# A change to a kernel

A Trainium2 kernel in raw Bass. Each change is traced through the code before it is run; then its result is given, and at the end why.

## The inputs

From the reference program:

~~~python
D_MODEL = 1024
BATCH = 1
SEQ = 256
DEPTH = 2
MEM_TOKENS = 256
GRID_W = 64
A_HEADS = 4
A_HEAD_DIM = D_MODEL // 8
A_WIDTH = A_HEADS * A_HEAD_DIM
A_CONV = 5
A_CHUNK = 128
B_HEADS = 8
B_HEAD_DIM = D_MODEL // 16
B_WIDTH = B_HEADS * B_HEAD_DIM
NA_ROWS = 8
NA_COLS = 16
C_HEADS = 8
C_HEAD_DIM = D_MODEL // 16
C_WIDTH = C_HEADS * 2 * C_HEAD_DIM
Q_BLOCK = 128
X_HEADS = 4
X_HEAD_DIM = D_MODEL // X_HEADS
FFN_HIDDEN = -(-8 * D_MODEL // (3 * 256)) * 256
ROPE_THETA = 10000.0
LN_EPS = 1e-5
DEEPNORM_ALPHA = (2 * DEPTH) ** 0.25
DEEPNORM_BETA = (8 * DEPTH) ** -0.25
N_EVEN = (DEPTH + 1) // 2
N_ODD = DEPTH // 2
EVEN_IN = 4 * A_WIDTH + 4 * A_HEADS + 3 * B_WIDTH
STATE_NEG = -1e30
CTX_LEN = 256
HEAD_DIM = 64
GROUP_W = D_MODEL // 4
N_HEADS = GROUP_W // HEAD_DIM
N_KV_HEADS = N_HEADS // 2
GQ = N_HEADS // N_KV_HEADS
KV_W = N_KV_HEADS * HEAD_DIM
IN_W = 5 * GROUP_W + 2 * (GROUP_W + 2 * KV_W)
SHORT_CONV = 3
CONF_CONV = 31
WINDOW = 128
N_EXPERTS = 16
EPS = 1e-6
def setup_inputs(seed=0):
    out = dict(first_inputs(seed))
    for name, value in second_inputs(seed + 1).items():
        if name != "x":
            out[name + "_2"] = value
    return out
def setup_inputs(seed=0):
    import zlib
    import numpy as np
    out = dict(_drawn_inputs(seed))
    spreads = {}
    factors = {'even_rpb': 8.0,
     'odd_lambda': 7.376,
     'odd_subln_g': 7.491,
     'ada_b_2': 3.68,
     'norm1_g_2': 8.0,
     'norm2_g_2': 45.183,
     'conv_b_b_2': 64.0,
     'conv_ln_g_2': 200.0,
     'conv_ln_b_2': 200.0,
     'sink_2': 8.0,
     'q_norm_g_2': 189.024,
     'k_norm_g_2': 64.0,
     'final_g_2': 200.0,
     'conv_b_w_2': 3.478}
    for name, (base, spread) in spreads.items():
        noise = np.random.default_rng([zlib.crc32(name.encode()), seed]).standard_normal(out[name].shape)
        drawn = base * np.exp(spread * noise) if base else spread * noise
        out[name] = __import__('jax').numpy.asarray(drawn.astype(out[name].dtype))
    for name, factor in factors.items():
        out[name] = (out[name] * factor).astype(out[name].dtype)
    return out
~~~

## The kernel

This version passes the check below. Parts that the changes do not touch are left out, as marked.

~~~python
import math
from contextlib import ExitStack
import numpy as np
import concourse.bass as bass
from concourse import mybir
F32 = mybir.dt.float32
F32R = mybir.dt.float32r
ALU = mybir.AluOpType
ACT = mybir.ActivationFunctionType
AX = mybir.AxisListType
P = 128
D = 1024
# ... lines 13 to 21 left out
C_HEADS = 8
# ... lines 23 to 38 left out
UK, UN = 4, 512
RING = 12
MEM_HI, X_HI, HI_AT, HI_SLOTS, RAW_AT, RAW_SLOTS = 0, 1, 2, 4, 6, 6
# ... lines 42 to 56 left out
EVENTS = ("const_in", "ident_in", "cols_in", "gate_b_in", "gate_w_in", "sink_in", "x_in", "mem_in", "ctx_in", "nab_in", "ln_row_in", "final_row_in", "xT", "proj",
          "var", "rstd", "x_ready", "x2", "conv", "silu", "gate_abs", "gate_exp", "gate_ln1", "gate_ln",
          "gate_rows", "gate_cols", "decay", "decay_exp", "nmax", "probs", "probs_exp",
          "probsT", "oT", "rope_out", "sq", "rms", "hid", "lam_in", "lam_sums", "lam_exps", "zero", "ssq", "sc_silu",
          "mods_rows", "mods", "diag", "gates_bc", "u_in", "uconv", "u_norm", "yb", "xhat", "hT", "aff_exp", "w_hi", "w_lo", "xT_hi", "y_hi", "y_lo", "h_full", "h_hi", "gate_w_hi",
          "aff", "top", "out_dma", "ab_in", "logit_max", "router_in", "gbc_free", "u_in2", "uvar", "ssq2", "short", "ssq_act")
def weight_plan(w):
    units = []
    def block(key, mat, n0, n1, kc=KC):
        m = mat.rearrange("(c p) n -> p c n", p=P)
        for h in range(0, kc, UK):
            units.append((key + (h // UK,), m[:, h:min(h + UK, kc), n0:n1]))
    def matrix(key, mat, kc=KC):
# ... lines 70 to 75 stand in the diff
    matrix(("even_out",), w["even_w_out"][0])
    for layer in range(DEPTH):
        if layer == 1:
            matrix(("odd_in",), w["odd_w_in"][0])
# ... lines 80 to 95 stand in the diff
            block(("in2", layer, b), w["w_in_2"][layer], n0, n1)
        matrix(("out2", layer), w["w_out_2"][layer])
        units.append((("experts", layer), None))
    return units
def experts_per_group(layer):
    return 2 if layer == 0 else 4
def moe_units(layer):
# ... lines 103 to 113 left out
    def mark(self, kind, key, n=1):
        self.count[kind] = self.count.get(kind, 0) + n
        assert (kind, key) not in self.seen, (kind, key)
# ... lines 117 to 119 left out
def build(nc, w, out, table, stop=None):
    marks = Marks(table)
    units = weight_plan(w)
    first2 = [key[0] for key, _ in units].index("in2")
    split_units = [u for u in range(first2) if units[u][0][0] != "ada"]
    place = {u: i for i, u in enumerate(split_units)}
    unit_at, n = {}, 0
    for key, _ in units:
        unit_at[key] = n
        n += 1 if key[0] != "experts" else len(moe_units(key[1])) * (NE // experts_per_group(key[1]))
    with ExitStack() as ctx:
# ... lines 131 to 138 left out
        ring, ring_r = both("ring", [P, RING, UK, UN])
# ... lines 140 to 200 left out
        dvar = area(6144, C_HEADS, SEQ)
# ... lines 202 to 219 left out
        mods_rows = [con("mlmask")[:, 256:768], con("sel4")]
# ... lines 221 to 245 left out
        raw_in = [sem(f"raw_in{i}") for i in range(RAW_SLOTS)]
# ... lines 247 to 250 left out
        def signal(kind, key, n=1):
            marks.mark(kind, key, n)
            return S[kind], n
        def after(kind, key):
            return S[kind], marks.value(kind, key)
        def slot_of(u):
            if u < first2:
                return RAW_AT + u % RAW_SLOTS, raw_in[u % RAW_SLOTS], 16 * (u // RAW_SLOTS + 1)
            v = u - first2
            return v % RING, ring_in[v % RING], 16 * (v // RING + 1)
        def hi_of(u):
            return ring_r[:, HI_AT + place[u] % HI_SLOTS]
# ... lines 263 to 266 left out
        def full(key):
            b, n = fills[key]
            return bank_full[b], n
        def freed(key):
            return bank_free[fills[key][0]], 1
        def bank_of(key):
            return bank[fills[key][0]]
# ... lines 274 to 292 left out
        def block2_units(layer):
            us = []
            for s in range(2 if layer == 0 else 1):
                for kind in range(2):
                    for h in range(N_HEADS):
                        kv = h // 2
                        tok = [0, SEQ] if s == 0 else [SEQ]
                        us.append(unit(f"mix{layer}", len(us), [half(qk, 4 * kind + h // 2, h % 2, SEQ * s)],
# ... lines 301 to 305 left out
            return us
# ... lines 307 to 312 left out
        def mem_units(layer):
            return [unit(f"mem{layer}", h, [qT[:, 2 * h, :], qT[:, 2 * h + 1, :]],
                         [[kT[:, 2 * h, :], kT[:, 2 * h + 1, :]]], X_HD ** -0.5,
                         [v_rows[:, kb, X_HD * h:X_HD * h + X_HD] for kb in range(2)],
                         [(y1T[:, 2 * h, :], 0), (y1T[:, 2 * h + 1, :], 0)], parts=[(x_hi[:, c], y1_lo[:, c]) for c in (2 * h, 2 * h + 1)]) for h in range(X_HEADS)]
        @block.tensor
        def _(pe):
            def open_bank(key, b):
                fills[key] = (b, filled[b] + 1)
                if filled[b]:
                    pe.wait_ge(bank_free[b], filled[b])
                filled[b] += 1
                return bank[b]
            dense = [0]
            def dense_bank(key):
                dense[0] += 1
                return open_bank(key, dense[0] % 4)
            def weights(key):
                slot, loaded, n = slot_of(unit_at[key])
                pe.wait_ge(loaded, n)
                return ring[:, slot]
            def w_block(key, kc=KC):
                halves = [weights(key + (h,)) for h in range(-(-kc // UK))]
                return lambda c: halves[c // UK][:, c % UK]
# ... lines 337 to 340 left out
            def read(key, n):
                for h in range(n):
                    last_reader[unit_at[key + (h,)]] = last_fill[0]
            def split_weights(key, h):
                u = unit_at[key + (h,)]
# ... lines 346 to 352 left out
            def half_through(key, h, mm):
                halves_read[0] += 1
                last_reader[unit_at[key + (h,)]] = (half_read, halves_read[0])
                mm.then_inc(half_read, 1)
            def project_T(key, src, width=512):
                out_banks = [dense_bank(key + ("out", j)) for j in range(width // 256)]
                last_out[key] = key + ("out", len(out_banks) - 1)
                for h in range(2):
                    hi, lo = split_weights(key, h)
                    for j, b in enumerate(out_banks):
                        for m in range(2):
                            c0 = (2 * j + m) * P
                            for c in range(UK):
                                mm = passes(b[:, SEQ * m:SEQ * m + SEQ], (hi[:, c, c0:c0 + P], lo[:, c, c0:c0 + P]), src(UK * h + c),
                                            h == m == c == 0, h == m == 1 and c == UK - 1)
# ... lines 368 to 371 left out
                last_reader[unit_at[key + (1,)]] = last_fill[0]
            def project_rows(key, src, kc=KC):
                out_banks = [dense_bank(key + ("out", t)) for t in range(T2)]
                last_out[key] = key + ("out", T2 - 1)
                for h in range(-(-kc // UK)):
                    hi, lo = split_weights(key, h)
                    for t, b in enumerate(out_banks):
                        for c in range(UK * h, min(UK * h + UK, kc)):
                            mm = passes(b[:, :], tuple(v[:, t * P:t * P + P] for v in src(c)), (hi[:, c - UK * h], lo[:, c - UK * h]),
# ... lines 381 to 385 left out
                last_reader[unit_at[key + (h,)]] = last_fill[0]
            def project_rows2(key, src, tiles):
                wb = w_block(key)
                for t in tiles:
                    b = dense_bank(key + ("out", t))
# ... lines 391 to 394 left out
            def to_T(key, rows, tiles):
                for t in tiles:
                    for h in range(2):
                        b = dense_bank(key + (t, h))
# ... lines 399 to 407 left out
            def scores(u):
                parts = 1 if u["keys"] == 256 else 2
                for part in range(parts):
                    b = open_bank(("s",) + u["key"] + (part,), 4 + u["n"] % 2 if parts == 1 else (4, 2)[u["n"] % 2] + part)
# ... lines 412 to 419 left out
            def turn(u):
                pe.wait_ge(*after("probs", u["key"]))
                pr = probs_of(u)
                for part in range(u["keys"] // 256):
                    key = ("pT",) + u["key"] + (part,)
                    b = open_bank(key, 6)
# ... lines 426 to 430 left out
            def values(u):
                pe.wait_ge(*after("probsT", u["key"]))
                b = open_bank(("o",) + u["key"], 7)
# ... lines 434 to 440 left out
            def attend(us, score=scores):
                for u in us[:2]:
                    score(u)
                for i in range(len(us) + 1):
                    if i < len(us):
                        turn(us[i])
                    if i + 2 < len(us):
                        score(us[i + 2])
                    if i:
                        values(us[i - 1])
# ... lines 451 to 460 left out
            for kind in range(2):
                g = dense_bank(("gates", kind))
# ... lines 463 to 471 left out
            g = open_bank(("gate_cols",), 7)
# ... lines 473 to 481 left out
            for h in range(A_HEADS):
                if h == 0:
                    pe.wait_ge(*after("const_in", 0))
                b = open_bank(("cb", h), 6)
# ... lines 486 to 491 left out
                b = open_bank(("s", "ml", h, 0), 4 + h % 2)
# ... lines 493 to 501 left out
            attend(na_units)
            pe.wait_ge(*after("oT", ("na", B_HEADS - 1)))
            def out_proj(key, kc=KC, src=y_parts):
                for nb in range(2):
                    project_rows(key + (nb,), src, kc)
            def norm_T(i):
                for t in range(T2):
                    pe.wait_ge(*after("x_ready", (i, t)))
# ... lines 510 to 516 stand in the diff
                        mm = pe.matmul(b[32 * j:32 * j + 32, :], scT[:, UK * h + k, :], ws[j][:, k],
                                       start=(h == 0 and k == 0), stop=(h == 1 and k == UK - 1))
                if h == 0:
                    half_through(("ada", l, g, 0), 3, mm)
                else:
                    mm.then_inc(*filled_now(key))
                for j in range(4):
                    last_reader[unit_at[key + (h, j)]] = last_fill[0] if h else (half_read, halves_read[0])
            def ada_T(l, g):
                pe.wait_ge(*after("mods_rows", (l, g)))
                b = dense_bank(("modsT", l, g))
                for q in range(4):
                    mm = pe.transpose(b[:, P * q:P * q + P], mods_rows[g % 2][:, P * q:P * q + P], ident)
                mm.then_inc(*filled_now(("modsT", l, g)))
            out_proj(("even_out",))
            for layer in range(DEPTH):
                if layer == 1:
                    pe.wait_ge(*after("xT", (2, T2 - 1, 1)))
                    for b in range(4):
                        project_T(("odd_in", b), x_parts)
                        for j in range(2):
                            for m in range(2):
                                c = 4 * b + 2 * j + m
                                pe.wait_ge(*after("proj", ("raw", c)))
                                r = open_bank(("rot", c), 4 + c % 2)
# ... lines 542 to 547 left out
                    def diff_scores(u):
                        for m in range(2):
                            h = u["n"]
                            b = open_bank(("s",) + u["key"] + (m,), (4, 2)[h % 2] + m)
# ... lines 552 to 555 left out
                    def square_sums(u):
                        pe.wait_ge(*after("ssq", u["n"]))
                        b = open_bank(("ss", u["n"]), u["n"] % 2)
# ... lines 559 to 574 left out
                if layer == 0:
                    pe.wait_ge(*after("xT", ("mem", T2 - 1, 1)))
                for b in range(2):
                    project_T(("mem_kv", layer, b), m_parts)
                for b in range(2, 4):
                    project_rows(("mem_kv", layer, b), m_parts)
                norm_T(n0)
                pe.wait_ge(*after("xT", (n0, T2 - 1, 1)))
# ... lines 583 to 589 stand in the diff
                pe.wait_ge(*after("xT", (n0 + 1, T2 - 1, 1)))
                for b in range(-(-FFN // UN)):
# ... lines 592 to 602 stand in the diff
                if layer == 0:
                    norm_T(n0 + 2)
            if stop:
                return
            for layer in range(DEPTH):
                seqs = 2 if layer == 0 else 1
                n_tok = SEQ * seqs
                tiles = range(2 * seqs)
                def gate_rows_of(kind):
                    for s in range(seqs):
                        pe.wait_ge(*after("diag", (layer, kind, s)))
                        for h in range(2):
                            b = dense_bank(("gbc", layer, kind, s, h))
                            pe.matmul(b[:, :], con("ones"), diag[:, 4 * h:4 * h + 4, :].rearrange("p a b -> p (a b)"),
                                      start=True, stop=True).then_inc(*filled_now(("gbc", layer, kind, s, h)))
                def hidden_T(kind, ts, use=None):
                    for t in ts:
                        pe.wait_ge(*after("xhat", (layer, kind, t)))
                    for c in range(KC):
                        b = dense_bank(("h", layer, kind, c))
# ... lines 623 to 634 left out
                def chunk(name, wb, at):
                    b = dense_bank(("c", layer, name))
# ... lines 637 to 639 left out
                def keys(name, wb, at):
                    for kv in range(2):
                        b = dense_bank(("c", layer, f"{name}{kv}"))
# ... lines 643 to 647 left out
                def values2(name, wb, at):
                    b = dense_bank(("c", layer, name))
# ... lines 650 to 654 left out
                def square_sums2(names):
                    for name in names:
# ... lines 657 to 659 left out
                        b = open_bank(("qss", layer, name), 4 + i)
                        pe.matmul(b[:, 0:n], con("blk64"), sq[:, i, 0:n], start=True, stop=True).then_inc(*filled_now(("qss", layer, name)))
                def rotations(names):
                    for name in names:
                        pe.wait_ge(*(after("proj", ("qk", layer, name)) if name[0] == "c" else after("rms", ("qk", layer, name))))
                        b = open_bank(("rot2", layer, name), 6 + int(name[2]))
# ... lines 666 to 688 left out
                for tp in range(seqs):
                    b = dense_bank(("u", layer, tp))
# ... lines 691 to 696 left out
                for c in range(2):
                    b = dense_bank(("ub", layer, c))
# ... lines 699 to 703 left out
                us = block2_units(layer)
                attend(us)
                pe.wait_ge(*after("oT", us[-1]["key"]))
# ... lines 707 to 710 left out
                logits = open_bank(("logits", layer), 6)
# ... lines 712 to 720 left out
                b = dense_bank(("affT", layer))
# ... lines 722 to 725 left out
                b = dense_bank(("posT", layer))
# ... lines 727 to 731 left out
                u0, U = unit_at[("experts", layer)] - first2, len(order)
# ... lines 733 to 736 left out
                with pe.Fori(0, NE // G) as i:
# ... lines 738 to 750 left out
                    def product(bi, dst, src):
                        for h in range(2):
# ... lines 753 to 755 left out
                            for c in range(UK):
                                for j in range(G):
                                    k = (2 * bi + h) * G + j
                                    mm = pe.matmul(dst[W * j:W * j + W, :], src[:, UK * h + c, W * j:W * j + W],
                                                   ring[:, (u0 + k) % RING, c, :], start=(h == 0 and c == 0),
                                                   stop=(h == 1 and c == UK - 1))
# ... lines 762 to 786 left out
        def _(sp):
            sp.dma_start(const[:, 0:P], w["consts"][:, 0:P]).then_inc(*signal("ident_in", 0, 16))
            sp.dma_start(x[:, 0:2, :], w["x"][0].rearrange("(t p) d -> p t d", p=P)).then_inc(*signal("x_in", 0, 16))
            def slot_before(u):
                if u < first2:
                    return u - RAW_SLOTS if u >= RAW_SLOTS else None
# ... lines 793 to 795 left out
                if slot >= RAW_AT:
                    return max(b for b in range(first2) if RAW_AT + b % RAW_SLOTS == slot)
                if slot >= HI_AT:
                    return max(b for b in split_units if HI_AT + place[b] % HI_SLOTS == slot)
                return unit_at[("mem_kv", DEPTH - 1, 3, 1)] if slot == MEM_HI else unit_at[("up", DEPTH - 1, FFN // UN, 1)]
            u, moe_last = 0, {}
            for key, view in units:
# ... lines 803 to 806 left out
                if key[0] == "experts":
# ... lines 808 to 810 left out
                    def load(k, expert):
                        name, nb, h, j = order[k % U]
                        view = w[name][layer, expert(j + (G if k >= U else 0))].rearrange("(c p) n -> p c n", p=P)
                        sp.dma_start(ring[:, (v + k) % RING], view[:, UK * h:UK * h + UK, UN * nb:UN * nb + UN])\
# ... lines 815 to 848 left out
        def _(pool):
# ... lines 850 to 854 left out
            def norm_rows_in(i):
                if i == 0:
                    pool.wait_ge(*after("oT", ("na", B_HEADS - 1)))
                else:
                    for t in range(T2):
                        pool.wait_ge(*after("x_ready", (i - 1, t)))
                for k, name in enumerate(("ln_g", "ln_b")):
# ... lines 862 to 868 stand in the diff
                kc, n = units[u][1].shape[1:]
                whole, lo = (r[:, slot_of(u)[0], 0:kc, 0:n] for r in (ring, ring_r))
                pool.wait_ge(*after("w_hi", u))
                pool.tensor_tensor(lo, whole, hi_of(u)[:, 0:kc, 0:n], ALU.subtract).then_inc(*signal("w_lo", u))
                if i == HI_SLOTS:
                    for r in range(ROWS):
                        pool.dma_start(nab[64 * (r % 2):64 * (r % 2) + 64, r // 2, :, :].rearrange("p h (i k) -> p h i k", k=GRID_W),
# ... lines 876 to 890 left out
        def _(act):
            steps = [0]
            def link(ins):
                steps[0] += 1
                ins.then_inc(act_step, 1)
                act.wait_ge(act_step, steps[0])
            def copy_T(key, dst, func=ACT.Copy):
                act.wait_ge(*full(key))
                n = dst.shape[1]
                act.activation(dst, bank_of(key)[:, :].rearrange("p (a b) -> p a b", a=n), func)\
                   .then_inc(*freed(key))
            split = [0]
            def split_through(n):
                while split[0] < min(n + 1, len(split_units)):
                    i = split[0]
                    u = split_units[i]
                    kc, n_col = units[u][1].shape[1:]
                    slot, loaded, count = slot_of(u)
                    if i >= HI_SLOTS:
                        act.wait_ge(*last_reader[split_units[i - HI_SLOTS]])
                    act.wait_ge(loaded, count)
                    act.activation(hi_of(u)[:, 0:kc, 0:n_col], ring[:, slot, 0:kc, 0:n_col], ACT.Copy).then_inc(*signal("w_hi", u))
                    split[0] += 1
            def follow(block_key, last=True, limit=len(split_units)):
                h = 0
                while block_key + (h,) in unit_at:
                    more = block_key + (h + 1,) in unit_at
                    if more or last:
                        split_through(min(limit, place[unit_at[block_key + (h,)]] + HI_SLOTS))
                    h += 1
            def evac(key, dst, func=ACT.Copy, a=None):
                block_key = key[:-2]
                projected = key[-2:-1] == ("out",) and unit_at[block_key + (0,)] in place
                if projected:
                    follow(block_key, last=False)
                act.wait_ge(*full(key))
                src = bank_of(key)[:, 0:int(np.prod(dst.shape[1:]))]
                if len(dst.shape) == 3:
                    src = src.rearrange("p (a b) -> p a b", a=dst.shape[1])
                link(act.activation(dst, src, func))
                act.sem_inc(*freed(key))
                if projected and key == last_out[block_key]:
                    follow(block_key)
            def done(kind, key):
                act.sem_inc(*signal(kind, key))
            def to_T(key, event, dst, t):
                for h in range(2):
                    act.wait_ge(*full(key + (h,)))
                    act.activation(dst[:, 4 * h:4 * h + 4, t * P:t * P + P], bank_of(key + (h,))[:, :].rearrange("p (a b) -> p a b", a=4),
                                   ACT.Copy).then_inc(*signal("xT_hi", event + (h,)))
            def roots(i, *blocks):
                for block_key in blocks:
                    follow(block_key, limit=place[max(u for u in split_units if units[u][0][:-1] == blocks[-1])])
# ... lines 944 to 946 left out
                if i == 0:
                    act.wait_ge(*after("zero", "scT"))
                    act.activation(scT[:, :, 0:2], col("cc", 0, 16).rearrange("p (c s) -> p c s", s=2), ACT.Silu)\
                       .then_inc(*signal("sc_silu", 0))
                follow(blocks[-1])
# ... lines 952 to 955 left out
            def exps(u, scale_in=True):
# ... lines 957 to 961 left out
                for t in range(2):
                    if u["bias"] is None:
                        key = ("s",) + u["key"] + (0 if parts == 1 else t,)
                        act.wait_ge(*full(key))
                        src = bank_of(key)[:, 0:512] if parts == 2 else bank_of(key)[:, 256 * t:256 * t + 256]
# ... lines 967 to 975 left out
                        link(act.activation(small[:, m, 4 + t:5 + t], u["sink"], ACT.Exp, bias=small[:, m, t:t + 1]))
                done("probs_exp", u["key"])
            def evac_T(u):
                if u["n"] >= 2:
                    act.wait_ge(*full(("o", u["key"][0], u["n"] - 2)))
                for part in range(u["keys"] // 256):
                    key = ("pT",) + u["key"] + (part,)
                    evac(key, probsT_of(u)[:, 2 * part:2 * part + 2, :])
                done("probsT", u["key"])
            def attend(us):
                for i in range(len(us) + 1):
                    if i < len(us):
                        exps(us[i])
                    if i:
                        evac_T(us[i - 1])
            act.dma_start(cols[:, :], w["cols"]).then_inc(*signal("cols_in", 0, 16))
            act.dma_start(gate_b[:, :], w["gate_b"]).then_inc(*signal("gate_b_in", 0, 16))
            split_through(0)
            for t in range(T2):
                to_T(("xT", "in", t), ("in", t), x_hi, t)
            split_through(HI_SLOTS - 1)
            for b in (0, 1):
                for j in range(2):
                    c = 4 * b + 2 * j
                    evac(("even_in", b, "out", j), qk_pad[:, c:c + 2, 2:2 + SEQ])
# ... lines 1001 to 1008 left out
            for t in range(T2):
                evac(("even_in", 2, "out", t), a_v[:, t, :])
            for j in range(2):
                evac(("even_in", 3, "out", j), a_oT[:, 2 * j:2 * j + 2, :], ACT.Sigmoid)
            done("proj", "a_o")
            act.wait_ge(*full(("gate_cols",)))
            g = bank_of(("gate_cols",))
# ... lines 1016 to 1022 left out
            for b in (4, 5):
                for j in range(2):
                    c = 4 * (b - 4) + 2 * j
                    evac(("even_in", b, "out", j), b_qkT[:, c:c + 2, :])
            for t in range(T2):
                evac(("even_in", 6, "out", t), b_v[:, t, :])
# ... lines 1029 to 1039 left out
            attend(na_units)
            for layer in range(DEPTH):
                if layer == 1:
# ... lines 1043 to 1045 left out
                    for b in range(4):
                        for j in range(2):
                            for m in range(2):
                                c = 4 * b + 2 * j + m
                                if m == 0:
                                    follow(("odd_in", b), last=False)
# ... lines 1052 to 1056 left out
                                link(act.activation(raw[:, c % 2, :], bank_of(("odd_in", b, "out", j))[:, 256 * m:256 * m + 256], ACT.Copy))
                                done("proj", ("raw", c))
                            act.sem_inc(*freed(("odd_in", b, "out", j)))
                        follow(("odd_in", b))
                    for b in (4, 5):
                        for t in range(T2):
                            evac(("odd_in", b, "out", t), v_rows[:, t, 512 * (b - 4):512 * (b - 4) + 512])
                            done("proj", ("odd_in", b, "out", t))
                    def diff_exps(u):
                        act.wait_ge(*after("nmax", u["key"]))
                        for m in range(2):
                            for t in range(2):
                                key = ("s",) + u["key"] + (m,)
                                link(act.activation(diff_probs(u, m)[:, t, :], bank_of(key)[:, 256 * t:256 * t + 256], ACT.Exp,
# ... lines 1071 to 1074 left out
                    def diff_out(u):
                        key = ("o",) + u["key"]
                        act.wait_ge(*full(key))
                        act.activation(u["y"][0][0], bank_of(key)[:, 0:SEQ], ACT.Copy)
                        if u["n"] >= 2:
                            act.wait_ge(*full(("ss", u["n"] - 2)))
                        link(act.activation(raw[:, u["n"] % 2, :], bank_of(key)[:, 0:SEQ], ACT.Square))
# ... lines 1082 to 1091 left out
                    act.activation(dvar, dvar, ACT.Sqrt).then_inc(*signal("rstd", "diff"))
# ... lines 1093 to 1096 left out
                name = ("even_out", "odd_out")[layer]
                roots(n0, (name, 0), (name, 1))
                for b in range(2):
                    for j in range(2):
                        c = 4 * b + 2 * j
                        evac(("mem_kv", layer, b, "out", j), kT[:, c:c + 2, :])
                for b in range(2, 4):
                    for t in range(T2):
                        evac(("mem_kv", layer, b, "out", t), v_rows[:, t, 512 * (b - 2):512 * (b - 2) + 512])
                norm_T(n0)
                for b in range(2):
                    for j in range(2):
                        c = 4 * b + 2 * j
# ... lines 1110 to 1115 stand in the diff
                    b, j = k // 2, k % 2
                    key = ("gate", layer, b, "out", j)
                    follow(("gate", layer, b), last=False)
                    act.wait_ge(*full(key))
                    if k >= 2:
                        act.wait_ge(*after("h_full", (layer, k - 2)))
                    link(act.activation(hsilu[:, k % 2, :], bank_of(key)[:, :], ACT.Silu))
                    act.sem_inc(*freed(key))
                    done("silu", (layer, k))
                    if key == last_out[key[:-2]]:
                        follow(("gate", layer, b))
                        follow(("up", layer, b))
                        for i in range(2 * b, k + 1):
                            act.wait_ge(*after("h_full", (layer, i)))
# ... lines 1130 to 1142 stand in the diff
                return
            def squares_of(layer, kind, ts):
                mine = scalar_tiles(layer, kind, ts)
                if (layer, kind) == (0, 0):
                    act.wait_ge(*after("ctx_in", 0))
                    act.wait_ge(*after("x_ready", (5, T2 - 1)))
                for t in mine:
# ... lines 1150 to 1155 left out
            for layer in range(DEPTH):
# ... lines 1157 to 1159 left out
                def gate_rows_of(kind):
                    for s in range(seqs):
                        for h in range(2):
# ... lines 1163 to 1165 left out
                            evac(("gbc", layer, kind, s, h), g_row[:, s, 512 * h:512 * h + 512])
# ... lines 1167 to 1171 left out
                def hidden_T(kind, ns):
                    for c in range(KC):
                        act.wait_ge(*full(("h", layer, kind, c)))
                        for s in range(ns):
                            ins = act.activation(xT[:, c, SEQ * s:SEQ * s + SEQ], bank_of(("h", layer, kind, c))[:, SEQ * s:SEQ * s + SEQ],
# ... lines 1177 to 1184 left out
                for i in range(2):
                    evac(("c", layer, f"bv{i}"), sig[:, i, 0:n_tok])
                    done("u_in", (layer, "v", i))
                for i in range(2):
# ... lines 1189 to 1191 left out
                    link(act.activation(sq[:, i, 0:n_tok], bank_of(key)[:, 0:n_tok], ACT.Sigmoid))
                    act.sem_inc(*freed(key))
                    done("u_in", (layer, "g", i))
                def qk_evac(name):
                    n = n_tok if name[1] == "q" else 2 * SEQ
                    evac(("c", layer, name), qk[:, QK_AT[name], 0:n])
# ... lines 1198 to 1210 left out
                evac(("c", layer, "dv"), v2[:, :, 1, :])
# ... lines 1212 to 1218 left out
                evac(("c", layer, "cv"), v2[:, :, 0, :])
                done("proj", ("v2", layer, "cv"))
                roots(("dk0", "dk1"))
                for j, name in enumerate(("ab0", "ab1", "ac0", "ac1")):
                    evac(("c", layer, name), y_lo[:, j, 0:n_tok])
# ... lines 1224 to 1227 left out
                for c in range(2):
# ... lines 1229 to 1231 left out
                    link(act.activation(y_lo[:, 2 + c, 0:n_tok], bank_of(key)[:, 0:n_tok], ACT.Silu, bias=col("cln_b", at), scale=col("cln_g", at)))
                    act.sem_inc(*freed(key))
                    done("yb", (layer, c))
                attend(block2_units(layer))
# ... lines 1236 to 1260 left out
        def _(dve):
            steps = [0]
            def link(ins):
                steps[0] += 1
                ins.then_inc(dve_step, 1)
                dve.wait_ge(dve_step, steps[0])
            def done(kind, key):
                dve.sem_inc(*signal(kind, key))
            def drop(key):
                dve.sem_inc(*freed(key))
            def ada_T(l, g):
                key = ("modsT", l, g)
                dve.wait_ge(*full(key))
                src = bank_of(key)[:, :].rearrange("p (q j r) -> p j q r", q=4, j=4)[:, :, :, 0:2]
                at = COLS["ada_b"][0] + 48 * l + 16 * g
                bias = cols[:, at:at + 16].rearrange("p (j q) -> p j q", j=4).unsqueeze(3).to_broadcast([P, 4, 4, 2])
                dst = mods_all[:, l, 16 * g:16 * g + 16, :].rearrange("p (j q) s -> p j q s", j=4)
                link(dve.tensor_tensor(dst, src, bias, ALU.add))
                drop(key)
            def residual_norm(i, key):
                for nb in range(2):
                    for t in range(T2):
# ... lines 1283 to 1285 left out
                        link(dve.scalar_tensor_tensor(xs, xs, ALPHA, bank_of(k)[:, :], ALU.mult, ALU.add))
# ... lines 1287 to 1291 left out
                for t in range(T2):
                    dve.wait_ge(*after("rstd", (i, t)))
                    link(dve.reciprocal(rstd[:, t:t + 1], std[:, t:t + 1]))
# ... lines 1295 to 1298 left out
            def rest_T(key, event, hi, lo, t):
                for h in range(2):
                    dve.wait_ge(*after("xT_hi", event + (h,)))
                    src = bank_of(key + (h,))[:, :].rearrange("p (a b) -> p a b", a=4)
# ... lines 1303 to 1309 left out
            def maxima(u):
# ... lines 1311 to 1314 left out
                for part in range(parts):
# ... lines 1316 to 1318 left out
                    src = bank_of(key)[:, :].rearrange("p (t k) -> p t k", k=u["keys"])
# ... lines 1320 to 1335 left out
            def normalise(u):
# ... lines 1337 to 1340 left out
                link(dve.reciprocal(small[:, m, 8:10], small[:, m, 2:4]))
# ... lines 1342 to 1344 left out
            def output(u, gate=None):
                key = ("o",) + u["key"]
                dve.wait_ge(*full(key))
                for i, (y, p0) in enumerate(u["y"]):
                    src = bank_of(key)[p0:p0 + y.shape[0], 256 * i:256 * i + 256]
# ... lines 1350 to 1361 left out
            def attend(us):
                for u in us[:2]:
                    maxima(u)
                for i in range(len(us) + 2):
                    if i < len(us):
                        normalise(us[i])
                    if i >= 2:
                        output(us[i - 2])
                    if i + 2 < len(us):
                        maxima(us[i + 2])
            def gates():
                dve.wait_ge(*after("gate_b_in", 0))
                dve.wait_ge(*after("xT", ("mem", T2 - 1, 1)))
                for kind, dst in ((0, g_in), (1, g_forget)):
                    dve.wait_ge(*full(("gates", kind)))
                    src = bank_of(("gates", kind))[0:4, :].rearrange("p (d k) -> p d k", d=2)
# ... lines 1378 to 1421 left out
            def decays(h):
# ... lines 1423 to 1425 left out
                for d in range(2):
                    cb = bank_of(("cb", h))[:, 256 * d:256 * d + 256].unsqueeze(1).to_broadcast([P, 2, SEQ])
# ... lines 1428 to 1431 left out
            def mixes(h):
# ... lines 1433 to 1436 left out
                for d in range(2):
                    for t in range(2):
                        e = decay[h % 2][:, d, t, :]
                        ins = dve.scalar_tensor_tensor(e, bank_of(key)[:, 256 * t:256 * t + 256], P ** -0.5, e, ALU.mult, ALU.mult,
# ... lines 1441 to 1449 left out
                link(dve.reciprocal(small[:, m, 8:12], big))
# ... lines 1451 to 1471 left out
            attend(na_units)
            dve.memset(scT, 0.0).then_inc(*signal("zero", "scT"))
            residual_norm(0, ("even_out",))
            for layer in range(DEPTH):
                n0 = 3 * layer
                if layer == 1:
# ... lines 1478 to 1488 left out
                    for c in range(16):
# ... lines 1490 to 1493 left out
                        link(dve.tensor_tensor(dst, bank_of(("rot", c))[:, 0:SEQ], con("sin1"), ALU.mult))
                        drop(("rot", c))
                        dve.tensor_tensor(dst, dst, rcos[:, c % 2, :], ALU.add).then_inc(*signal("rope_out", c))
                    def diff_maxima(u):
                        m = u["n"] % 2
                        for k in range(2):
                            key = ("s",) + u["key"] + (k,)
                            dve.wait_ge(*full(key))
                            link(dve.tensor_reduce(small[:, m, 12 + 2 * k:14 + 2 * k],
                                                   bank_of(key)[:, :].rearrange("p (t k) -> p t k", t=2), AX.X, ALU.max))
                        link(dve.tensor_scalar(small[:, m, 0:4], small[:, m, 12:16], -u["scale"], None, ALU.mult))
                        done("nmax", u["key"])
                    def diff_normalise(u):
                        m = u["n"] % 2
                        dve.wait_ge(*after("probs_exp", u["key"]))
                        link(dve.reciprocal(small[:, m, 8:12], small[:, m, 4:8]))
# ... lines 1510 to 1517 left out
                    for u in diff_units[:2]:
                        diff_maxima(u)
                    for i in range(C_HEADS + 2):
                        if i < C_HEADS:
                            diff_normalise(diff_units[i])
                        if i >= 2:
# ... lines 1524 to 1533 stand in the diff
                        y = y1T[:, h, :]
                        dve.scalar_tensor_tensor(y, y, lam[:, 6:7], dvar[:, h, :], ALU.mult, ALU.mult)\
                           .then_inc(*signal("oT", ("diff", h)))
                    for h in range(C_HEADS):
                        dve.wait_ge(*after("y_hi", ("diff", h)))
                        dve.tensor_tensor(y1_lo[:, h], y1T[:, h, :], x_hi[:, h], ALU.subtract).then_inc(*signal("y_lo", ("diff", h)))
                    residual_norm(n0, ("odd_out",))
                norm_T(n0)
                attend(mem_units(layer))
                residual_norm(n0 + 1, ("mem_o", layer))
                norm_T(n0 + 1)
                for k in range(FC // 2):
                    key = ("up", layer, k // 2, "out", k % 2)
                    dve.wait_ge(*after("silu", (layer, k)))
                    dve.wait_ge(*full(key))
                    link(dve.tensor_tensor(hT[:, 2 * k:2 * k + 2, :].rearrange("p a b -> p (a b)"), bank_of(key)[:, :], hsilu[:, k % 2, :], ALU.mult))
                    drop(key)
                    done("h_full", (layer, k))
                    if key == last_out[key[:-2]]:
                        for i in range(k // 2 * 2, k + 1):
                            dve.wait_ge(*after("h_hi", (layer, i)))
# ... lines 1555 to 1562 stand in the diff
                    norm_T(n0 + 2)
            if stop:
                return
            def gate_diag(layer, kind, seqs):
                for s in range(seqs):
                    if s:
                        dve.wait_ge(*full(("gbc", layer, kind, 0, 1)))
# ... lines 1570 to 1572 left out
            def norm_rows(layer, kind, ts):
# ... lines 1574 to 1582 left out
                link(dve.reciprocal(rstd[:, 0:len(ts)], std[:, 0:len(ts)]))
# ... lines 1584 to 1591 left out
            for layer in range(DEPTH):
# ... lines 1593 to 1623 left out
                for names in (("dq0", "dq1"), ("dk0", "dk1")):
                    for i, name in enumerate(names):
# ... lines 1626 to 1628 left out
                        link(dve.tensor_scalar(qvar[:, i, 0:n], bank_of(key)[:, 0:n], 1.0 / HD, EPS, ALU.mult, ALU.add))
                        drop(key)
                        done("ssq", ("qk", layer, name))
                    for i, name in enumerate(names):
                        n = n_tok if name[1] == "q" else 2 * SEQ
                        dve.wait_ge(*after("rstd", ("qk", layer, name)))
                        link(dve.reciprocal(qvar[:, i, 0:n], qvar[:, i, 0:n]))
# ... lines 1636 to 1638 left out
                for name in ("dq0", "dq1", "dk0", "dk1", "cq0", "cq1", "ck0", "ck1"):
# ... lines 1640 to 1642 left out
                    dve.tensor_tensor(rtmp[:, 0, :], bank_of(key)[:, 0:SEQ], con("sin2"), ALU.mult)
# ... lines 1644 to 1647 left out
                for i in range(2):
# ... lines 1649 to 1651 left out
                    seq = [v.rearrange("p (s k) -> p s k", k=SEQ) for v in (y_lo[:, 2 + i, 0:n_tok], bank_of(key)[:, 0:n_tok])]
# ... lines 1653 to 1661 left out
                for tp in range(seqs):
                    key = ("u", layer, tp)
                    dve.wait_ge(*full(key))
                    for t in range(2):
                        link(dve.bn_stats(stats[:, 2 * tp + t, 0, :], bank_of(key)[:, 256 * t:256 * t + 256]))
# ... lines 1667 to 1669 left out
                link(dve.reciprocal(rstd[:, 0:len(tiles)], std[:, 0:len(tiles)]))
                for tp in range(seqs):
                    key = ("u", layer, tp)
                    for t in range(2):
                        tt = 2 * tp + t
                        ins = dve.tensor_scalar(u_rows[:, tt, :], bank_of(key)[:, 256 * t:256 * t + 256], mv[:, tt, 0:1], rstd[:, tt:tt + 1],
# ... lines 1676 to 1679 left out
                attend(block2_units(layer))
                dve.wait_ge(*after("gates_bc", (layer, 0)))
                n = 0
                for nb in range(2):
                    for t in tiles:
                        key = ("out2", layer, nb, "out", t)
                        dve.wait_ge(*full(key))
                        link(dve.tensor_tensor(btmp[:, n % 2, :], bank_of(key)[:, :], g_row[:, t // 2, 512 * nb:512 * nb + 512], ALU.mult))
# ... lines 1688 to 1699 left out
                lg = bank_of(key)[:, 0:NE * L].rearrange("p (s t e) -> p s t e", s=seqs, t=T2)
# ... lines 1701 to 1707 left out
                link(dve.reciprocal(total, peak))
# ... lines 1709 to 1714 left out
                link(dve.tensor_copy(left[0:R, :], bank_of(key)[0:R, 0:SEQ]))
# ... lines 1716 to 1725 left out
                link(dve.tensor_copy(posT[:, :, :, :].rearrange("p t s e -> p t (s e)")[:, :, 0:R],
                                     bank_of(key)[:, 0:P].rearrange("p (t r) -> p t r", t=T2)[:, :, 0:R]))
# ... lines 1728 to 1817 left out
WEIGHTS = ("x", "mem", "even_w_in", "even_w_out", "odd_w_in", "odd_lambda", "odd_w_out", "mem_wq", "mem_wkv", "mem_wo",
           "ffn_w_gu", "ffn_w_down", "ln_g", "ln_b", "ctx_2", "ada_w_2", "w_in_2", "sink_2", "w_out_2", "router_w_2",
# ... lines 1820 to 1855 left out
~~~

## The check

Each version is built for the chip and then run in the instruction-level simulator with its race detector on. The run must end, and the outputs must be finite and agree with the reference within bounds. A version can fail by a data race, a semaphore race, a deadlock, NaN or inf, wrong values, a read of memory that it has not written, or a refusal by the build. The simulator fills memory that was never written with NaN and refuses most reads of bytes that still belong to an earlier tile. The race detector takes semaphore waits and drains, with what follows from them, as order. Queue order serves between TensorE's matmuls and transposes, except in the row-tile case below; on another engine it does not order a compute instruction's write after an earlier compute instruction's read, whatever the distance. It also counts as data races, when nothing orders them, two engines on one PSUM bank and 32-partition quadrant, reads included; two matmuls from different row tiles of one tiling mode into one bank and quadrant; and two Pool instructions in which different Q7 cores both read or both write the same 16 partitions, the cores being counted from each operand's start partition. A wait on an engine's compute instruction covers its earlier compute instructions. Most reads of SBUF or PSUM bytes last written under another tensor's name are refused, padding included.

## Change 1, to the kernel above

~~~diff
--- before.py
+++ after.py
@@ -70,6 +70,11 @@
         n = mat.shape[1]
         for b in range(0, n, UN):
             block(key + (b // UN,), mat, b, min(b + UN, n), kc)
+    def ada_half(layer, g, h):
+        ada = w["ada_w_2"][layer].rearrange("(c p) n -> p c n", p=P)
+        for j in range(4):
+            c = 4 * g + j
+            units.append((("ada", layer, g, h, j), ada[:, UK * h:UK * h + UK, UN * c:UN * c + UN]))
     e = w["even_w_in"][0]
     for b, n0 in enumerate((0, 512, 1024, 1536, 2064, 2576, 3088)):
         block(("even_in", b), e, n0, n0 + 512)
@@ -80,16 +85,15 @@
             matrix(("odd_out",), w["odd_w_out"][0])
         matrix(("mem_kv", layer), w["mem_wkv"][layer])
         matrix(("mem_q", layer), w["mem_wq"][layer])
+        for h in range(2):
+            ada_half(layer, 0, h)
         matrix(("mem_o", layer), w["mem_wo"][layer])
         for b in range(0, FFN, UN):
             n = min(UN, FFN - b)
             block(("gate", layer, b // UN), w["ffn_w_gu"][layer], b, b + n)
             block(("up", layer, b // UN), w["ffn_w_gu"][layer], FFN + b, FFN + b + n)
-            g, h = b // UN // 2, b // UN % 2
-            ada = w["ada_w_2"][layer].rearrange("(c p) n -> p c n", p=P)
-            for j in range(4):
-                c = 4 * g + j
-                units.append((("ada", layer, g, h, j), ada[:, UK * h:UK * h + UK, UN * c:UN * c + UN]))
+            if b // UN < 4:
+                ada_half(layer, 1 + b // UN // 2, b // UN % 2)
         matrix(("down", layer), w["ffn_w_down"][layer], FC)
     for layer in range(DEPTH):
         for b, n0, n1 in IN2_BLOCKS:
@@ -510,7 +514,10 @@
                     to_T(("xT", i), lambda t: x[:, t, :], [t])
             def ada_rows(l, g, h):
                 key = ("ada", l, g)
-                b = open_bank(key, 6 + g % 2) if h == 0 else bank_of(key)
+                if h == 1:
+                    b = bank_of(key)
+                else:
+                    b = open_bank(key, 5 + g) if g else dense_bank(key)
                 ws = [weights(key + (h, j)) for j in range(4)]
                 for k in range(UK):
                     for j in range(4):
@@ -583,7 +590,11 @@
                 for b in range(2):
                     project_T(("mem_q", layer, b), x_parts)
                 pe.wait_ge(*after("proj", ("mem_q", layer, 1, "out", 1)))
+                if layer == 0:
+                    pe.wait_ge(*after("sc_silu", 0))
+                ada_rows(layer, 0, 0)
                 attend(mem_units(layer))
+                ada_rows(layer, 0, 1)
                 pe.wait_ge(*after("oT", (f"mem{layer}", X_HEADS - 1)))
                 out_proj(("mem_o", layer))
                 norm_T(n0 + 1)
@@ -592,11 +603,10 @@
                     width = min(UN, FFN - b * UN)
                     project_T(("gate", layer, b), x_parts, width)
                     project_T(("up", layer, b), x_parts, width)
-                    if b == 0 and layer == 0:
-                        pe.wait_ge(*after("sc_silu", 0))
-                    ada_rows(layer, b // 2, b % 2)
-                    if b in (2, 4):
-                        ada_T(layer, b // 2 - 1)
+                    if b < 4:
+                        ada_rows(layer, 1 + b // 2, b % 2)
+                    if b in (0, 2):
+                        ada_T(layer, b // 2)
                 pe.wait_ge(*after("hid", (layer, FC // 2 - 1)))
                 ada_T(layer, 2)
                 out_proj(("down", layer), FC, hid_T)
@@ -862,7 +872,7 @@
                     pool.dma_start(ln_row[:, k, :], w[name][i // 3, i % 3].partition_broadcast(P))\
                         .then_inc(*signal("ln_row_in", (i, k), 16))
             def place_of(*key):
-                return place[unit_at[key]] + HI_SLOTS
+                return place[unit_at[key]] + HI_SLOTS - 1
             at = {place_of("even_out", 0, 0): 0, place_of("mem_q", 0, 0, 0): 1, place_of("gate", 0, 0, 0): 2,
                   place_of("odd_in", 0, 0): 3, place_of("mem_q", 1, 0, 0): 4, place_of("gate", 1, 0, 0): 5}
             for i, u in enumerate(split_units):
@@ -1110,6 +1120,10 @@
                         evac(("mem_q", layer, b, "out", j), qT[:, c:c + 2, :])
                         done("proj", ("mem_q", layer, b, "out", j))
                 attend(mem_units(layer))
+                if layer:
+                    act.wait_ge(*full(("modsT", 0, 2)))
+                evac(("ada", layer, 0), mods_rows[0])
+                done("mods_rows", (layer, 0))
                 roots(n0 + 1, ("mem_o", layer, 0), ("mem_o", layer, 1))
                 norm_T(n0 + 1)
                 for k in range(FC // 2):
@@ -1130,13 +1144,14 @@
                             c = 2 * i
                             hi = hT_hi[0][:, c:c + 2] if c < 16 else hT_hi[1][:, c - 16:c - 14]
                             act.activation(hi, hT[:, c:c + 2, :], ACT.Copy).then_inc(*signal("h_hi", (layer, i)))
-                        if b % 2:
-                            if b == 5:
+                        if b in (1, 3):
+                            g = 1 + b // 2
+                            if g == 2:
                                 act.wait_ge(*full(("modsT", layer, 0)))
                             elif layer:
-                                act.wait_ge(*full(("modsT", 0, b // 2)))
-                            evac(("ada", layer, b // 2), mods_rows[b // 2 % 2])
-                            done("mods_rows", (layer, b // 2))
+                                act.wait_ge(*full(("modsT", 0, 1)))
+                            evac(("ada", layer, g), mods_rows[g % 2])
+                            done("mods_rows", (layer, g))
                 roots(n0 + 2, ("down", layer, 0), ("down", layer, 1))
                 norm_T(n0 + 2)
             if stop:
@@ -1524,10 +1539,9 @@
                             dve.wait_ge(*full(("ss", i - 2)))
                             link(dve.tensor_scalar(dvar[:, i - 2, :], bank_of(("ss", i - 2))[:, 0:SEQ], 1.0 / P, LN_EPS, ALU.mult, ALU.add))
                             drop(("ss", i - 2))
+                            link(dve.reciprocal(dvar[:, i - 2, :], dvar[:, i - 2, :]))
                         if i + 2 < C_HEADS:
                             diff_maxima(diff_units[i + 2])
-                        if i >= 2:
-                            link(dve.reciprocal(dvar[:, i - 2, :], dvar[:, i - 2, :]))
                     done("rms", "diff")
                     dve.wait_ge(*after("rstd", "diff"))
                     for h in range(C_HEADS):
@@ -1555,8 +1569,8 @@
                             hi = hT_hi[0][:, 2 * i:2 * i + 2] if i < 8 else hT_hi[1][:, 2 * i - 16:2 * i - 14]
                             dve.tensor_tensor(hT_lo[:, 2 * i:2 * i + 2], hT[:, 2 * i:2 * i + 2, :], hi, ALU.subtract)\
                                .then_inc(*signal("hid", (layer, i)))
-                        if k // 2 in (2, 4):
-                            ada_T(layer, k // 4 - 1)
+                        if k // 2 in (0, 2):
+                            ada_T(layer, k // 4)
                 ada_T(layer, 2)
                 residual_norm(n0 + 2, ("down", layer))
                 if layer == 0:
~~~

### Trace

1. The hunks, in order.
   - weight_plan: adds `ada_half`, which appends four ("ada", layer, g, h, j) units. Group 0 (8 units) now stands between mem_q and mem_o. Groups 1 and 2 follow up blocks 0 to 3.
   - PE `ada_rows`: group 0 takes a dense bank (0 to 3), group 1 takes bank 6, group 2 takes bank 7.
   - PE memory attention: waits on sc_silu in layer 0, then half 0 of group 0, `attend`, half 1.
   - PE ffn loop: `ada_rows(layer, 1 + b // 2, b % 2)` for b < 4; `ada_T` for b in (0, 2).
   - Pool: `place_of` is one index earlier.
   - ACT: evacuates ("ada", layer, 0) into mods_rows[0] after `attend`. In the ffn loop it evacuates groups 1 and 2 at b = 1 and 3.
   - DVE: the dvar reciprocal moves before diff_maxima. `ada_T` moves to k // 2 in (0, 2).

2. Unit numbering around memory attention, layer 0. Call ("mem_q",0,0,0) unit q. D = 1024 gives KC = 8 chunks and UK = 4, so each 512-wide block has two units. mem_q has 1024 columns: q to q+3. The ada group 0 units are q+4 to q+7 (h = 0) and q+8 to q+11 (h = 1). mem_o is q+12 to q+15. Before the change mem_o began at q+4. `split_units` leaves out ada, so with place[q] = p, mem_q has places p to p+3 and mem_o(0,0) still has place p+4. The distance in places stayed 4, while the distance in units grew from 4 to 12.

3. Raw slots. `slot_of` gives `RAW_AT + u % RAW_SLOTS` with RAW_SLOTS = 6, and a count `16 * (u // RAW_SLOTS + 1)` on raw_in[u % 6]. `slot_before` returns u - 6. The loads walk `for key, view in units` in order. Unit q+4 reuses the slot of q-2, and q+9 reuses that of q+3, so all ada units up to q+9 can load once mem_q is read. Unit q+10 reuses the slot of q+4, which is ada half 0, j = 0. Unit q+12, mem_o(0,0), reuses the slot of q+6, ada half 0, j = 2. The exact wait line in the sync block is left out, but q+12 cannot validly be stored before q+6 has been read.

4. Can PE itself feed ada half 1? Half 0 needs q+4 to q+7, all loadable. It ends in `half_through(("ada", l, g, 0), 3, mm)`, and all four units get that half_read value. Then q+10 and q+11 may load and half 1 can run. PE's own order of reads, mem_q, ada, mem_o, matches the unit order.

5. Who else needs mem_o's load? ACT splits weights ahead. The last mem_kv evacuation calls `follow(block_key)` with last=True. Its h = 1 pass gives `split_through(place + HI_SLOTS)` = (p-1)+4 = p+3, so `split[0]` becomes p+4. All of mem_q is split by then.

6. ACT then reaches `evac(("mem_q", layer, 0, "out", 0), ...)`. `key[:-2]` is ("mem_q",0,0), and `key[-2:-1] == ("out",)` with unit q in place, so projected is true. It runs `follow(block_key, last=False)`. At h = 0, `more` is true because ("mem_q",0,0,1) exists. The call is `split_through(min(limit, place[...] + HI_SLOTS))` = split_through(p+4), as limit defaults to len(split_units). The loop bound is p+5, so one trip runs with i = p+4, which is mem_o(0,0), unit q+12.

7. That trip first waits `last_reader[split_units[p]]`, PE's finish with unit q. PE reaches that: project_T of mem_q needs only its own split weights, xT and dense banks. Next comes `act.wait_ge(loaded, count)` for unit q+12. ACT is now held until mem_o(0,0) is loaded. It has not yet executed `act.wait_ge(*full(key))`, nor any mem_q copy.

8. Does PE reach ada half 0 regardless? It projects mem_q blocks 0 and 1. Then the retained line `pe.wait_ge(*after("proj", ("mem_q", layer, 1, "out", 1)))` stands before `ada_rows(layer, 0, 0)`. ACT issues that signal by `done("proj", ...)` after the evac of block 1, j = 1. ACT is at block 0, j = 0, in step 7. So PE does not read q+4 to q+7.

9. The cycle: ACT waits for the load of q+12. That load waits for PE's read of q+6, and even q+10 ahead of it waits for q+4. PE's read of q+4 waits for ACT's mem_q proj signal, which is behind ACT's wait. No other engine issues that signal, and each edge is fixed by program order or slot count, so it closes on every schedule.

10. Was the earlier plan free of this shape? Before, q+4 reused the slot of q-2, a mem_kv unit already read. In the ffn, ACT at gate block b asks for gate b+1, unit g+8. Its slot predecessor is g+2, up(b,0), which PE reads without needing gate b's evacuation. That distance is unchanged for b < 4 and is safe. Only the eight units after mem_q form a long gap behind a PE wait on ACT.

11. Could the Pool shift break the cycle? `place_of` now fires norm_rows_in at place+3, so norm_rows_in(1) comes before the lo of mem_q(1,1) and waits on x_ready(0, t). DVE produces that before mem_q is needed. It opens no load for q+10, so it neither helps nor hurts here.

12. Remaining places, briefly. sc_silu is issued in `roots(0, ...)`, ahead of mem_kv, so that wait is met. Memory attention has 256 keys, so scores use banks 4 and 5, turn uses 6, values 7; the dense ada bank is left alone. mem_o opens four dense banks, the fourth being ada's, and ACT frees it after `attend`. Group g = 1 on bank 6 and g = 2 on bank 7 go through `open_bank`, which waits bank_free. The rewrite of mods_rows[0] by group 2 waits on modsT 0 of the layer. In layer 1 group 0 waits on modsT (0,2), and group 1 waits on (0,1).

13. The DVE reciprocal follows the linked tensor_scalar that writes the same dvar slice, and is linked itself. `done("rms", "diff")` still comes after all eight. That hunk changes only the order.

14. Weighing: the bank, mods_rows and reciprocal changes close. The certain fault is the three-way wait in layer 0, met at the first mem_q evacuation, before any output is written. The forecast is a deadlock.

Verdict before the run: it deadlocks (chance of passing: 4 in 100).

### Result

The version deadlocked.

~~~text
DeadlockException: Deadlock detected!
simulate(): machine quiescent with 17 timeline(s) still parked — deadlock:
  core 0 I-10283: parked on SemWait { wait: SyncWait { sync_type: semaphore, id: 238, ant_name: Some("raw_in2"), wait_mode: sem_ge_imm, wait_value: Some(112), wait_reg: None }, receive_overhead_ns: 8 }
  core 0 I-12995: parked on SemWait { wait: SyncWait { sync_type: semaphore, id: 212, ant_name: Some("bank_full4"), wait_mode: sem_ge_imm, wait_value: Some(7), wait_reg: None }, receive_overhead_ns: 7 }
  core 0 I-1609: parked on SemWait { wait: SyncWait { sync_type: semaphore, id: 113, ant_name: Some("proj"), wait_mode: sem_ge_imm, wait_value: Some(11), wait_reg: None }, receive_overhead_ns: 12 }
  core 0 I-8573: parked on SemWait { wait: SyncWait { sync_type: semaphore, id: 242, ant_name: Some("half_read"), wait_mode: sem_ge_imm, wait_value: Some(16), wait_reg: None }, receive_overhead_ns: 0 }
  core 0 I-9659: parked on SemWait { wait: SyncWait { sync_type: semaphore, id: 154, ant_name: Some("w_hi"), wait_mode: sem_ge_imm, wait_value: Some(31), wait_reg: None }, receive_overhead_ns: 35 }
[cut]
~~~

## Trying a fix

Step 9 found it: raw_in2 at 112 is unit 38, mem_o(0,0); half_read at 16 is ada half 0; proj at 11 holds PE; w_hi at 31 is unit 38's split. Block 1 would also ask for unit 40 before half 1. ACT must not split past mem_q there.

~~~diff
--- before.py
+++ after.py
@@ -924,5 +924,5 @@
             def follow(block_key, last=True, limit=len(split_units)):
                 h = 0
-                while block_key + (h,) in unit_at:
+                while block_key[0] != "mem_q" and block_key + (h,) in unit_at:
                     more = block_key + (h + 1,) in unit_at
                     if more or last:
~~~

The last mem_kv block has already split all four mem_q units, and roots(n0 + 1, ...) splits all four mem_o units after attention and the ada evacuation. ACT therefore signals proj without needing raw slots that ada still owns, in both layers, and the split order is unchanged. Moving only PE's ada calls would meet the full dense banks. The remaining risk is a left-out wait or a hidden fault in the moved ffn groups, whose printed slot and bank distances appear to close. Chance of passing: 83 in 100.

The patched version passed the check.

The run confirms that the skip in `follow` removes the deadlock in both layers; it was not run on a chip. It cures the fault and keeps every hunk. It gives up splitting mem_o during mem_q's evacuations, so ACT splits it only after memory attention and the ada evacuation, although the loads of units 38 and 39 need only half 0 of ada. By the printed waits, a split of those two placed after the mem_q proj signals could be admitted. The ffn hunks passed only together with the rest, so none is proven alone.

## Why change 1 failed

The rule comes from the code: `slot_of` reuses a raw slot every RAW_SLOTS = 6 units, and loads run in unit order, so a look-ahead wait needs the read of the unit six before, and the reads that the loads ahead of it wait for. In the passing kernel unit q+4 was mem_o(0,0) itself and reused the slot of mem_kv unit q-2, already read. A chip would hang too: these are real semaphore waits in a cycle.

The trace in hindsight. The forecast was right. Steps 6 to 9 decided it, and the message agrees with them. One side remark, in step 11, is false; the verdict does not rest on it.

Step 3 left open the unseen wait line of the load; the wait on half_read bears out its reading. Step 11's "comes before the lo of mem_q(1,1)" is false: the printed Pool loop body begins with the `w_hi` wait and the `w_lo` subtraction of its unit, so a call made at place p+3 can only follow them, in the left-out lines. It comes after the lo of mem_q(1,1) and before the `w_hi` wait of mem_o(0,0), which leaves the cycle as it is. Step 12 placed ada in a dense bank that mem_o's fourth reuses, which recounts correctly. The trace named no second fault, and the patched version showed none.

To carry over. When units are inserted into an in-order weight stream with few slots, recompute for each look-ahead wait which units' reads free the awaited slot and the slots of the loads queued ahead of it, and whether their reader waits, by a signal or a bank, on the engine looking ahead.
